# A change to a kernel

A Trainium2 kernel in Tile. Each change is traced through the code before it is run; then its result is given, and at the end why.

## The inputs

From the reference program:

~~~python
D_MODEL = 2048
BATCH = 1
SEQ = 256
DEPTH = 1
N_META = 16
BLOCK = 128
PAD = BLOCK - N_META
EPS = 1e-6
MASK_VALUE = -1e30
FOX_HEADS = 8
FOX_HEAD_DIM = D_MODEL // 16
FOX_WIDTH = FOX_HEADS * FOX_HEAD_DIM
GLA_HEADS = 4
GLA_KEY_WIDTH = D_MODEL // 2
GLA_VAL_WIDTH = D_MODEL
GLA_DK = GLA_KEY_WIDTH // GLA_HEADS
GLA_DV = GLA_VAL_WIDTH // GLA_HEADS
GLA_RANK = 16
GLA_TAU = 16.0
GLA_CHUNK = 64
D_FF = 4 * D_MODEL
SPLITS = (FOX_WIDTH, FOX_WIDTH, FOX_WIDTH, FOX_HEADS,
          GLA_KEY_WIDTH, GLA_KEY_WIDTH, GLA_VAL_WIDTH, GLA_VAL_WIDTH, GLA_RANK,
          D_MODEL, D_MODEL)
D_IN_PROJ = 3 * FOX_WIDTH + FOX_HEADS + 2 * GLA_KEY_WIDTH + 2 * GLA_VAL_WIDTH + GLA_RANK + 2 * D_MODEL
kernel_name = "fox_gla_gated_hybrid_block"
_drawn_inputs = setup_inputs
def setup_inputs(seed: int = 0) -> dict:
    key = jax.random.key(seed)
    ks = jax.random.split(key, 16)
    nrm = lambda k, shape, fan_in: jax.random.normal(k, shape, jnp.float32) * (fan_in ** -0.5)
    gain = lambda k, shape: 1.0 + 0.02 * jax.random.normal(k, shape, jnp.float32)
    return {
        "x": jax.random.normal(ks[0], (BATCH, SEQ, D_MODEL), jnp.float32),
        "meta_tokens": jax.random.normal(ks[1], (N_META, D_MODEL), jnp.float32),
        "norm_mix_g": gain(ks[2], (DEPTH, D_MODEL)),
        "w_in": nrm(ks[3], (DEPTH, D_MODEL, D_IN_PROJ), D_MODEL),
        "b_forget": jax.random.uniform(ks[4], (DEPTH, FOX_HEADS), jnp.float32, 1.0, 5.0),
        "w_alpha2": nrm(ks[5], (DEPTH, GLA_RANK, GLA_KEY_WIDTH), GLA_RANK),
        "b_alpha": 0.01 * jax.random.normal(ks[6], (DEPTH, GLA_KEY_WIDTH), jnp.float32),
        "gla_norm_g": gain(ks[7], (DEPTH, GLA_VAL_WIDTH)),
        "w_o_fox": nrm(ks[8], (DEPTH, FOX_WIDTH, D_MODEL), FOX_WIDTH),
        "w_o_gla": nrm(ks[9], (DEPTH, GLA_VAL_WIDTH, D_MODEL), GLA_VAL_WIDTH),
        "w_out": nrm(ks[10], (DEPTH, D_MODEL, D_MODEL), D_MODEL),
        "norm_mlp_g": gain(ks[11], (DEPTH, D_MODEL)),
        "w_ff1": nrm(ks[12], (DEPTH, D_MODEL, D_FF), D_MODEL),
        "w_ff2": nrm(ks[13], (DEPTH, D_FF, D_MODEL), D_FF),
        "final_norm_g": gain(ks[14], (D_MODEL,)),
    }
def setup_inputs(seed=0):
    import zlib
    import numpy as np
    out = dict(_drawn_inputs(seed))
    spreads = {}
    factors = {'norm_mix_g': 3.667,
     'b_alpha': 8.0,
     'gla_norm_g': 8.0,
     'norm_mlp_g': 11.643,
     'final_norm_g': 7.759}
    for name, (base, spread) in spreads.items():
        noise = np.random.default_rng([zlib.crc32(name.encode()), seed]).standard_normal(out[name].shape)
        drawn = base * np.exp(spread * noise) if base else spread * noise
        out[name] = __import__('jax').numpy.asarray(drawn.astype(out[name].dtype))
    for name, factor in factors.items():
        out[name] = (out[name] * factor).astype(out[name].dtype)
    return out
~~~

## The kernel

This version passes the check below. Parts that the changes do not touch are left out, as marked.

~~~python
from contextlib import ExitStack, nullcontext
import concourse.bass as bass
import concourse.tile as tile
from concourse import mybir
from concourse._compat import with_exitstack
F32 = mybir.dt.float32
F32R = mybir.dt.float32r
BF16 = mybir.dt.bfloat16
I32 = mybir.dt.int32
AF = mybir.ActivationFunctionType
ALU = mybir.AluOpType
AX = mybir.AxisListType
PSUM = bass.MemoryType.PSUM
P = 128
D = 2048
KT = D // P
NM = 16
NT = 256
NA = NM + NT
# ... lines 20 to 25 left out
NG = 4
MASKED = -1e30
BIG = 3.0e38
RAW = 5
NL = 4
# ... lines 31 to 36 left out
def stream():
# ... lines 38 to 59 left out
    for g in range(NG):
# ... lines 61 to 64 left out
def trunk(ctx: ExitStack, tc: tile.TileContext, hT, w_small, w_all, consts, w_alpha2, out):
    nc = tc.nc
    serial = [0]
    def nm(s):
        serial[0] += 1
        return f"{s}_{serial[0]}"
    const = ctx.enter_context(tc.tile_pool(name="const", bufs=1))
    keep = ctx.enter_context(tc.tile_pool(name="keep", bufs=1))
    wp = ctx.enter_context(tc.tile_pool(name="wp", bufs=5))
    tmp = ctx.enter_context(tc.tile_pool(name="tmp", bufs=2))
    dram = ctx.enter_context(tc.tile_pool(name="dram", bufs=1, space=bass.MemoryType.DRAM))
    pg = ctx.enter_context(tc.tile_pool(name="pg", bufs=3, space=PSUM))
    px = ctx.enter_context(tc.tile_pool(name="px", bufs=5, space=PSUM))
    cum = ExitStack()
    lin = cum.enter_context(tc.tile_pool(name="lin", bufs=1))
    def bank(pool, s):
        return pool.tile([P, 512], F32, tag="bank", name=nm(s))
    waiting = []
    def later(n, fn):
        waiting.append([n, fn])
    def issued():
        for e in list(waiting):
            e[0] -= 1
            if e[0] <= 0:
                waiting.remove(e)
                e[1]()
    def flush():
        while waiting:
            issued()
    chunk = [0]
    HK = KT // 2
    def pair(meta=False, low=False):
        n = HK * P
        w = wp.tile([P, 2 * n + 64], F32R, tag="w", name=nm("w"))
        a, b = (0, 20) if meta else (56, 56) if low else (24, 24)
        return [w[:, at : at + n].rearrange("p (k m) -> p k m", m=P) for at in (a, n + b)]
    def weight_half(c, i, hi=None, meta=False, low=False):
        raw = wp.tile([P, HK * P], F32, tag="raw", name=nm("raw"), bufs=RAW)
        upper, lo = pair(meta, low)
        if hi is None:
            hi = upper
        def step(k0, n):
            k = slice(k0, k0 + n)
            cols = slice(k0 * P, (k0 + n) * P)
            nc.sync.dma_start(raw[:, cols], w_all[c][:, i * HK * P + cols.start : i * HK * P + cols.stop])
            r = raw.rearrange("p (k m) -> p k m", m=P)[:, k, :]
            copied = nc.scalar.copy(hi[:, k, :], r).ins
            return copied, nc.vector.tensor_tensor(lo[:, k, :], r, hi[:, k, :].bitcast(F32), op=ALU.subtract).ins
        return hi, lo, step
    def next_weights(keep_hi=None, meta=False, low=False):
        c = chunk[0]
        chunk[0] += 1
        parts = []
        for i in range(2):
            hi, lo, step = weight_half(c, i, None if keep_hi is None else keep_hi[:, HK * i : HK * (i + 1), :], meta, low)
            copied = step(0, HK)
            parts.append((hi, lo))
        made(*copied)
        return lambda k: (parts[k // HK][0][:, k % HK, :], parts[k // HK][1][:, k % HK, :])
    behind = []
    def made(copied, cut, units=2):
        for e in list(behind):
            e[0] -= units
            if e[0] <= 0:
# ... lines 129 to 154 stand in the diff
        return x.rearrange("p o t -> p (o t)")
    def mac2(ps, hi, lo, x, first, last):
        nc.tensor.matmul(steps(ps), hi, steps(row(x)), start=first, stop=False)
        nc.tensor.matmul(steps(ps[:, 0:NT]), lo, steps(x[:, 0, :]), start=False, stop=last)
    def mac3(ps, hi, lo, k, first, last):
        if hi is not None:
            nc.tensor.matmul(steps(ps[:, X_LO]), hi, steps(x_lo[:, k]), start=first, stop=False, skip_group_check=True)
        if lo is not None:
            nc.tensor.matmul(steps(ps[:, 0:NA]), lo, steps(x_hi[:, k]), start=False, stop=last and hi is None, skip_group_check=True)
        if hi is not None:
            nc.tensor.matmul(steps(ps[:, 0:NA]), hi, steps(x_hi[:, k]), start=False, stop=last, skip_group_check=True)
    def gemm2(w, x, k0=0, nk=KT, pool=None, last=None):
        ps = bank(pool or pg, "ps")
        for k in range(nk):
            hi, lo = w(k0 + k)
            if last is None or k < nk - 1:
                mac2(ps, hi, lo, x[:, k], k == 0, k == nk - 1)
            else:
                nc.tensor.matmul(steps(ps), hi, steps(row(x[:, k])), start=False, stop=False)
# ... lines 174 to 195 stand in the diff
        n = 4 * NT
        for t, r in enumerate(rows):
            nc.vector.transpose(both[:, 0:n].rearrange("p (i t j r) -> p t i j r", i=4, t=2, r=32)[:, t],
                                r().rearrange("p j (i s) -> p i j s", i=4, s=32))
        there = far or dram.tile([P, n], F32, tag="there", name=nm("there"), bufs=2)
        def away():
            for c in range(4):
                nc.scalar.dma_start(there.rearrange("(i s) (c e) -> c s i e", i=4, c=4)[c],
                                    both[32 * c : 32 * c + 32, 0:n].rearrange("s (i e) -> s i e", i=4))
        behind.append([slots[0], away])
        if reload:
            behind.append([slots[0], reload])
        if far is None:
            back = both[:, n:]
            behind.append([slots[1], lambda: nc.scalar.dma_start(back, there)])
            behind.append([slots[2], lambda: then(returned(back))])
    def returned(back):
        return back.rearrange("p (c t j r) -> p j t c r", c=4, t=2, r=32)
    def turned_parts(dst, b, back):
        for t in range(2):
            hi, lo = (dst[:, 4 * b : 4 * b + 4, o, P * t : P * t + P].rearrange("p j (c r) -> p j c r", r=32)
                      for o in range(2))
            split_to(hi, lo, back[:, :, t])
    def gemm_all(w):
        ps = bank(pg, "psa")
        for k in range(KT):
            hi, lo = w(k)
            mac3(ps, hi, lo, k, k == 0, k == KT - 1)
        join(ps)
        issued()
        return ps
    def join(ps):
        b = tmp.tile([P, NM], F32, tag="join", name=nm("join"))
        nc.scalar.copy(b, ps[:, NA : NA + NM])
        nc.vector.tensor_tensor(ps[:, 0:NM], ps[:, 0:NM], b, op=ALU.add)
    def total(ps, t=None):
        b = tmp.tile([P, NT], F32, tag="evb", name=nm("evb"), bufs=1)
        nc.scalar.copy(b, ps[:, NT:512])
        if t is None:
            t = tmp.tile([P, NT], F32, tag="evt", name=nm("evt"), bufs=4)
        nc.vector.tensor_tensor(t, ps[:, 0:NT], b, op=ALU.add)
        return t
    def split_to(dst_hi, dst_lo, src):
        nc.scalar.copy(dst_hi, src)
        nc.vector.tensor_tensor(dst_lo, src, dst_hi.bitcast(F32), op=ALU.subtract)
    def split(pool, tag, src, bufs=None):
        kw = {} if bufs is None else {"bufs": bufs}
        hi = pool.tile(list(src.shape), F32R, tag=tag + "h", name=nm(tag + "h"), **kw)
        lo = pool.tile(list(src.shape), F32R, tag=tag + "l", name=nm(tag + "l"), **kw)
        split_to(hi, lo, src)
        return hi, lo
    def three(out, lhs, rhs, first, last):
        nc.tensor.matmul(out, lhs[0], rhs[0], start=first, stop=False)
        nc.tensor.matmul(out, lhs[0], rhs[1], start=False, stop=False)
        nc.tensor.matmul(out, lhs[1], rhs[0], start=False, stop=last)
# ... lines 251 to 254 left out
    def halves(n):
        return [scratch[0].tile([P, NA], F32R, tag=t, name=nm(t), bufs=1)[:, 0:n] for t in ("csh", "csl")]
    def root_of_sums(y, ps, part, v, scale):
        hi, lo = halves(y.shape[-1])
        split_to(hi, lo, part)
        nc.tensor.matmul(ps, ones_r[:, 0:P], hi, start=True, stop=False)
        nc.tensor.matmul(ps, ones_r[:, 0:P], lo, start=False, stop=True)
        root(y, ps, v, part, scale)
    def root(y, ps, v, r, scale):
        nc.vector.tensor_scalar(v, ps, scale, EPS, op0=ALU.mult, op1=ALU.add)
        nc.vector.tensor_scalar(r.bitcast(I32), v.bitcast(I32), 1, None, op0=ALU.logical_shift_right)
        nc.vector.tensor_scalar(y.bitcast(I32), r.bitcast(I32), -1.0, 1597463007.0, op0=ALU.mult, op1=ALU.add)
        for _ in range(3):
            nc.vector.tensor_tensor(r, y, y, op=ALU.mult)
            nc.vector.scalar_tensor_tensor(r, r, -0.5, v, op0=ALU.mult, op1=ALU.mult)
            nc.vector.scalar_tensor_tensor(y, r, 1.5, y, op0=ALU.add, op1=ALU.mult)
    def operand(pool, name, nk=KT, at=0, **kw):
        t = pool.tile([P, at + nk * 2 * NT], F32R, name=nm(name), **kw)
        return t[:, at:].rearrange("p (k o t) -> p k o t", o=2, t=NT)
    h = keep.tile([P, KT, NA + 3], F32, tag="h", name="h")
    ROW = 576
    x_row = keep.tile([P, 0 + KT * ROW + 24], F32R, tag="s1", name="x")[:, 0 : 0 + KT * ROW].rearrange(
# ... lines 277 to 279 left out
    X_LO = slice(NM, NM + NA)
# ... lines 281 to 283 left out
    room = keep.tile([P, KT * 2 * NT + 64], F32, tag="s2", name="room")
# ... lines 285 to 300 left out
    warm = bank(px, "warm")
    first_ps = [bank(pg if c < 3 else px, "ps") for c in range(NF)]
    sqs = [take(4, NA) for _ in range(2)]
    acc = take(4, NA)
    meta = take(KT, NM)
    def first_weights(c0, n, k0):
        raw = wp.tile([P, HK * P], F32, tag="raw", name=nm("raw"), bufs=RAW)
        hi, lo = pair()
        r, hi, lo = (t[:, 0 : 2 * n * P].rearrange("p (c k m) -> p c k m", k=2, m=P)
                     for t in (raw, hi.rearrange("p k m -> p (k m)"), lo.rearrange("p k m -> p (k m)")))
        def load(c, m):
            return nc.sync.dma_start(r[:, c : c + m], w_all[c0 + c : c0 + c + m, :, k0 * P : (k0 + 2) * P].rearrange(
                "c p (k m) -> p c k m", m=P))
        def cut(c, m, ks=slice(0, 2)):
            cs = slice(c, c + m)
            i = nc.scalar.copy(hi[:, cs, ks], r[:, cs, ks])
            nc.vector.tensor_tensor(lo[:, cs, ks], r[:, cs, ks], hi[:, cs, ks].bitcast(F32), op=ALU.subtract)
            return i.ins
        return hi, lo, load, cut
    def load_h(eng, k0, n):
        eng.dma_start(h[:, k0 : k0 + n, :], hT[:, k0 : k0 + n, :])
    def square(q):
        sq = acc if q == 0 else sqs[q % 2]
        nc.scalar.activation(sq, h[:, 4 * q : 4 * q + 4, 0:NA], AF.Square)
        if q:
            nc.vector.tensor_tensor(acc, acc, sq, op=ALU.add)
    stages = {}
    def load_stage(s, part):
        c0, n = ((0, 4), (4, 3))[part]
        w = first_weights(c0, n, 2 * s)
        stages.setdefault(s, []).append(w)
# ... lines 332 to 337 left out
    for cols in (NT, NT, NT, NT):
        nc.tensor.matmul(warm[:, 0:cols], ones[:, 0:P], ones[:, 0:cols], start=True, stop=True)
# ... lines 340 to 343 left out
    for s in range(KT // 2):
        if s + 3 < KT // 2:
            with tc.issue_after(load_stage(s + 3, 0).ins):
                load_h(nc.sync, 2 * s + 6, 2)
            last = load_stage(s + 3, 1).ins
        wa, wb = stages[s]
        for kk in range(2):
            k = 2 * s + kk
            nc.scalar.activation(x_hi[:, k], h[:, k, 0:NA], AF.Identity, scale=gain(0, k))
            nc.vector.scalar_tensor_tensor(x_lo[:, k, 0:NT], h[:, k, NM:NA], gain(0, k),
                                           x_hi[:, k, NM:].bitcast(F32), op0=ALU.mult, op1=ALU.subtract)
            xm = meta[:, k, :]
            nc.gpsimd.tensor_tensor(xm, h[:, k, 0:NM], gain(0, k).to_broadcast([P, NM]), op=ALU.mult)
            nc.gpsimd.tensor_tensor(x_lo[:, k, NT:], xm, x_hi[:, k, 0:NM].bitcast(F32), op=ALU.subtract)
            if s == 0:
                wa[3](0, 2, slice(kk, kk + 1))
            elif kk == 0:
                for w, n in ((wa, 4), (wb, 3)):
                    copied = w[3](0, n)
        if s == 0:
            wa[3](2, 2)
            for kk in range(2):
                copied = wb[3](0, 3, slice(kk, kk + 1))
        at = [(w[0][:, c], w[1][:, c]) for w, n in ((wa, 4), (wb, 3)) for c in range(n)]
        def products(c, k, part):
            hi, lo = at[c][0][:, k % 2, :], at[c][1][:, k % 2, :]
            ps, st, sp = first_ps[c], k == 0, k == KT - 1
            if c == NF - 1:
                mac3(ps, hi if part == 0 else None, lo if part else None, k, st, sp and part == 1)
            elif part == 0:
                nc.tensor.matmul(steps(ps), hi, steps(row(x[:, k])), start=st, stop=False)
            else:
                nc.tensor.matmul(steps(ps[:, 0:NT]), lo, steps(x[:, k, 0]), start=False, stop=sp)
        if s < KT // 2 - 1:
            groups = [range(4), range(4, NF)] if s else [range(2), range(2, 4), range(4, NF)]
            order = [(c, 2 * s + kk, part) for g in groups for kk in range(2) for part in range(2) for c in g]
        else:
            order = [(c, 2 * s + kk, part) for c in range(NF) for kk in range(2) for part in range(2)]
        for o in order:
            products(*o)
        if s in (3, 5, 6, 7):
            with tc.issue_after(copied):
                square((3, 5, 6, 7).index(s))
    chunk[0] = NF
    nc.gpsimd.memset(wa2, 0.0)
    with tc.issue_after(last):
# ... lines 390 to 393 left out
    nc.vector.tensor_tensor(acc[:, 0:2, :], acc[:, 0:2, :], acc[:, 2:4, :], op=ALU.add)
    nc.vector.tensor_tensor(acc[:, 0, :], acc[:, 0, :], acc[:, 1, :], op=ALU.add)
    small = []
    for i in range(2):
        w = pair(meta=True)[0]
        nc.gpsimd.memset(w.bitcast(F32), 0.0)
        ws = wsm[:, HK * i : HK * (i + 1), :]
        nc.scalar.copy(w[:, :, 0:40], ws)
        nc.vector.tensor_tensor(w[:, :, 64:104], ws, w[:, :, 0:40].bitcast(F32), op=ALU.subtract)
        small.append(w)
    rb = keep.tile([P, NA], F32, tag="rb", name="rb")
    def norm1():
        root_of_sums(rb, bank(px, "prb")[:, 0:NA], acc[:, 0, :], acc[:, 1, :], 1.0 / D)
    rbt = rb[:, NM:NA]
    ga = lin.tile([P, NA], F32R, name="ga")
    nc.gpsimd.memset(ga.bitcast(F32), 0.0)
    both = take(NA)
    fc = take(NA)[32:40]
    eb_all = lin.tile([P, 8, NT], F32, name="eb_all")
    ends = lin.tile([P, 8, 5], F32, name="ends")
    en_all = lin.tile([P, 8, NA], F32, name="en_all")
    def decays(hd):
        pz = bank(px, "pz"), bank(px, "pz")
        wst = halves(NT)[0]
        nc.scalar.copy(wst, wa2[:, 2 * P * hd : 2 * P * (hd + 1)])
        nc.vector.tensor_tensor(wst[64:80], wa2[64:80, 2 * P * hd : 2 * P * (hd + 1)], wst[64:80].bitcast(F32),
                                op=ALU.subtract)
# ... lines 421 to 440 left out
        nc.vector.tensor_tensor(four, four, half.unsqueeze(3).to_broadcast([P, 2, 4, C]), op=ALU.subtract)
# ... lines 442 to 472 left out
    def padded(pool, name, cols, dtype=F32):
# ... lines 474 to 489 left out
    def gla_head(hd, sg, ready=None):
# ... lines 491 to 547 left out
        def turn(i, vT):
            if not pv:
                pv.extend(bank(px, s) for s in ("p0", "p1"))
            cols = slice(P * i, P * (i + 1))
            nc.tensor.transpose(pv[0][:, cols], vT[:, 0:P], ident)
            nc.tensor.transpose(pv[1][:, cols], vT[:, P : 2 * P], ident)
            if i == 3:
                p2 = bank(px, "p2")[:, 0:P]
                nc.tensor.transpose(p2, vg, ident)
                split_to(*v0, pv[0])
                nc.scalar.copy(v1, pv[1])
                nc.scalar.copy(vz, p2)
# ... lines 560 to 569 left out
        def outputs():
# ... lines 571 to 573 left out
            parts = [(slice(P * n, P * (n + 1)), pos[n // 2][:, NT * (n % 2) : NT * (n % 2 + 1)], n % 2) for n in range(4)]
# ... lines 575 to 609 left out
    att = cum.enter_context(tc.tile_pool(name="att", bufs=1, reuse_waits="tile"))
# ... lines 611 to 615 left out
    ps = bank(pg, "psa")
# ... lines 617 to 645 left out
    late = branches.enter_context(tc.tile_pool(name="late", bufs=1, reuse_waits="tile"))
    of = operand(late, "of", FOX_H, at=24)
    fox = ExitStack()
    att = fox.enter_context(tc.tile_pool(name="fox", bufs=2, reuse_waits="tile"))
# ... lines 650 to 661 left out
    def fox_head(hd):
        fk = att.tile([P, NA], F32, tag="fk", name=nm("fk"))
        fq = att.tile([P, NT], F32, tag="fq", name=nm("fq"))
        ps = gemm_all(next_weights(meta=True))
# ... lines 666 to 694 left out
        ps = gemm_all(next_weights(meta=True))
# ... lines 696 to 713 left out
        def turn_p():
            pt = bank(px, "pt")
# ... lines 716 to 740 left out
        def fill_corners(pu, vz, pz):
            nc.tensor.matmul(pu[:, 2 * P : 3 * P], vz, pz, start=True, stop=True)
            nc.vector.tensor_tensor(og4, og4, pu[:, 2 * P : 3 * P].rearrange("p (h c q) -> p h c q", c=2, q=NM),
                                    op=ALU.add)
            hi, lo = (of[:, hd - 3 : hd + 1, o, :].rearrange("p h (c q) -> p h c q", q=P)[:, :, :, P - NM :]
                      for o in range(2))
            split_to(hi, lo, og4)
# ... lines 748 to 754 left out
    def token_sums(dst, src, temp):
# ... lines 756 to 758 left out
        nc.vector.tensor_tensor(c, src(0, 1), src(1, 1), op=ALU.add)
        nc.vector.tensor_tensor(s3, src(0, 0), src(0, 1), op=ALU.subtract)
        nc.vector.tensor_tensor(d, c, src(0, 0), op=ALU.subtract)
        nc.vector.tensor_tensor(s4, src(1, 0), d, op=ALU.subtract)
        split_to(dst[:, :, :, 0, :], dst[:, :, :, 1, :], v)
    def gate(**kw):
        t = total(gemm2(next_weights(), x, **kw))
        nc.gpsimd.tensor_tensor(t, t, rbt, op=ALU.mult)
        s = late.tile([P, NT], F32, tag="gate", name=nm("gate"), bufs=5)
        nc.scalar.activation(s, t, AF.Sigmoid)
        return s
    x_end = late.tile([P, NT + 64], F32R, name="x_end")[:, 32 : 32 + NT]
    nc.scalar.copy(x_end, x[:, KT - 1, 0, :])
    r1_row = late.tile([P, 6], F32, name="r1")
    r1 = r1_row[:, 0:2]
    line1 = dram.tile([1, NT], F32, name="line1")
# ... lines 775 to 777 left out
    s_x = keep.tile([P, 16 * P + 64], F32R, tag="h", name="s_x")[:, SX_AT : SX_AT + 16 * P].rearrange(
        "p (s k o m) -> p s k o m", k=2, o=2, m=P)
    gains = r1_row[:, 2:6].unsqueeze(2)
    v4, v4s = (wp.tile([P, HK * P], F32, tag="raw", name=nm("raw"), bufs=RAW) for _ in range(2))
# ... lines 782 to 784 left out
    nc.vector.tensor_tensor(v4, v4, gains.to_broadcast([P, 4, NT]), op=ALU.mult)
    v4 = v4.rearrange("p k (t c r) -> p k t c r", t=2, r=32)
    token_sums(s_x, lambda i, t: v4[:, 2 * i : 2 * i + 2, t], v4s)
    ahead = [gate(last=x_end if i == 4 else None) for i in range(5)]
# ... lines 789 to 791 left out
    mp = mix.enter_context(tc.tile_pool(name="mix", bufs=1, reuse_waits="tile"))
    yf = mp.tile([P, 4, NT], F32, name="yf")
    def fetched(c0, k0, hold=None, pairs=False):
        if hold:
            raw = hold_pool[0].tile([P, HK * P], F32, tag=hold, name=nm(hold))
        else:
            raw = wp.tile([P, HK * P], F32, tag="raw", name=nm("raw"), bufs=RAW)
        cols = slice(k0 * P, (k0 + 2) * P)
        if pairs:
            for c in range(2):
                nc.sync.dma_start(raw[:, HK * P // 2 * c : HK * P // 2 * (c + 1)].rearrange("p (h e) -> p h e", h=2),
                                  w_all[c0 + c].rearrange("p (h e) -> p h e", h=2)[:, :, cols])
            return raw
        nc.sync.dma_start(raw.rearrange("p (c k m) -> p c k m", k=2, m=P),
                          w_all[c0 : c0 + 4, :, cols].rearrange("c p (k m) -> p c k m", m=P))
        return raw
    def cut(raw, low=False):
        hi, lo = (t.rearrange("p k m -> p (k m)").rearrange("p (k c m) -> p k c m", k=2, m=P) for t in pair(low=low))
        r = raw.rearrange("p (c k m) -> p k c m", k=2, m=P)
        copied = nc.scalar.copy(hi, r).ins
        made(copied, nc.vector.tensor_tensor(lo, r, hi.bitcast(F32), op=ALU.subtract).ins, 1)
        return [t.rearrange("p k c m -> p k (c m)") for t in (hi, lo)]
    def less(dst, a, b):
        tc.keep_in_program_order(nc.vector.tensor_tensor(dst, a, b, op=ALU.subtract))
    hold_pool = [None]
    def product_into(ps, xs, w, start=False):
        for k in range(2):
            hi, lo = w[0][:, k, :], w[1][:, k, :]
            xh, xl = xs(k, 0), xs(k, 1)
            for i, (l, r) in enumerate(((xh, hi), (xh, lo), (xl, hi))):
                nc.tensor.matmul(steps(ps), l, steps(r), start=start and k == 0 and i == 0, stop=False,
                                 skip_group_check=True)
    def tokens(x, t, k0):
        return lambda k, o: x[:, k0 + k, o, P * t : P * t + P]
    def pair_of(f1, x, sums, evict, even, by_rows=False, low=False):
        f2 = f1 + 4
        pools = dict(x=px, v=px, y=pg, z=pg) if low else dict(x=px, v=px, y=px, z=px) if even else dict(
            x=pg, v=pg, y=pg, z=px)
        banks, got = {}, {}
        def bk(n):
            if n not in banks:
                banks[n] = bank(pools[n], "b" + n)
# ... lines 834 to 836 left out
        def own(t, k0):
            return tokens(x, t, k0)
        def split_of(raw):
            return cut(raw, low)
        def summed(i):
            return lambda k, o: sums[:, i, k, o, :]
        def plain(f, k0):
            w = split_of(fetched((f1, f2)[f], k0))
            for t in (0, 1):
                product("yxzv"[2 * f + t], own(t, k0), w)
        def held():
            got["b"], got["c"] = fetched(f2, 0, "hb"), fetched(f2, 2, "hc")
        def step1():
            r11 = fetched(f1, 0)
            w = split_of(r11)
            got["a"] = hold_pool[0].tile([P, HK * P], F32, tag="ha", name=nm("ha"))
            less(got["a"], got["b"], r11)
            product("x", own(0, 0), w, True)
            nc.scalar.copy(bk("y"), bk("x"))
        def step2():
            w = split_of(got["a"])
            less(got["a"], got["c"], got["a"])
            product("v", summed(0), w, True)
            got["m5"] = hold_pool[0].tile([P, 512], F32, tag="m5", name=nm("m5"))
            nc.scalar.copy(got["m5"], bk("v"))
        def step3():
            w = split_of(got["a"])
            less(got["b"], got["c"], got["b"])
            product("x", summed(1), w)
            nc.vector.tensor_tensor(bk("z"), bk("x"), got["m5"], op=ALU.add)
        def step4():
            product("x", summed(2), split_of(got["b"]))
            nc.vector.tensor_tensor(bk("v"), bk("x"), got["m5"], op=ALU.add)
        def step5():
            product("z", summed(3), split_of(got["c"]))
        def step6():
            r21 = fetched(f1, 2)
            w = split_of(r21)
            less(got["a"], r21, got["a"])
# ... lines 876 to 880 left out
        if by_rows:
            order = [(f, k) for k0 in (4, 8) for f in (0, 1) for k in (k0, k0 + 2)]
# ... lines 883 to 885 left out
        def rest(f, k0):
            plain(f, k0)
            if k0 == KT - 2:
                out(f)
        return [held, step1, step2, step3, step4, step5, step6, step7], [lambda e=e: rest(*e) for e in order]
    A0 = chunk[0]
    def columns():
        hold_pool[0] = mp
        waiting_rows, far, made_s = {}, [], {}
        def lone(b, which, k0):
            key = (which, b)
            if k0 == 0:
                waiting_rows[key] = [bank(pg if which == "gla" else px, which), bank(px, which)]
            src, c0 = (og, A0 + 14 * b) if which == "gla" else (of, A0 + 14 * b + 12)
            w = cut(fetched(c0, k0, pairs=which == "fox"), True)
            for t, ps in enumerate(waiting_rows[key]):
                product_into(ps, tokens(src, t, k0), w, k0 == 0)
            if which == "fox" and k0 == 6:
                joined(b)
        def gated(b, f, pt):
            g = "gf"[f]
            u = made_s[b, g] = mp.tile([P, 2, 512], F32, tag="s" + g, name=nm("s" + g))
            for t, ps in enumerate(pt):
                nc.scalar.activation(u[:, t, :], ps, AF.Sigmoid, scale=r1[:, t : t + 1])
            if g == "g":
                for t, ps in enumerate(waiting_rows["gla", b]):
                    nc.vector.tensor_tensor(u[:, t, :], ps, u[:, t, :], op=ALU.mult)
        def joined(b):
            sf, sg = made_s[b, "f"], made_s[b, "g"]
            for t, ps in enumerate(waiting_rows["fox", b]):
                nc.vector.tensor_tensor(sf[:, t, :], ps, sf[:, t, :], op=ALU.mult)
            for t in range(2):
                nc.vector.tensor_tensor(sf[:, t, :], sf[:, t, :], sg[:, t, :], op=ALU.add)
            far.append(dram.tile([P, 4 * NT], F32, tag="far", name=nm("far"), bufs=3))
            turn([lambda t=t: cells(sf[:, t, :]) for t in range(2)], None, sg.rearrange("p t f -> p (t f)"),
                 far=far[b], slots=(8,))
        made_pairs = [pair_of(A0 + 14 * b + 4, x, s_x, lambda f, pt, b=b: gated(b, f, pt), True, low=True)
# ... lines 923 to 927 left out
            work += [lambda b=b, k=k: lone(b, "fox", k) for k in range(0, KT // 2, 2)]
        at = {}
        for n, i in enumerate((-1, 1, 3, 5, 7, 9, 10, 12)):
            at.setdefault(i, []).append(made_pairs[0][0][n])
        for b in (1, 2):
            for n, i in enumerate((-3, -2, 0, 2, 3, 4, 6, 7)):
                at.setdefault(24 * b + i, []).append(made_pairs[b][0][n])
        for run in at[-1]:
            run()
        for i, run in enumerate(work):
            run()
            for step in at.get(i, []):
                step()
            issued()
        chunk[0] += 42
        backs = [mp.tile([P, 4 * NT], F32, tag=t, name=nm("back")) for t in ("ha", "hb", "hc")]
        for b in (0, 1):
            nc.scalar.dma_start(backs[b], far[b])
        behind.append([11, lambda: nc.scalar.dma_start(backs[2], far[2])])
        return backs
    backs = columns()
    residual[0] = keep.tile([P, KT, NA + 3], F32, tag="h", name="h2")
    def reload_h(k0):
        nc.sync.dma_start(residual[0][:, k0 : k0 + 4, :], hT[:, k0 : k0 + 4, :])
    for j0 in (12, 14):
        gates = ahead[0:4] if j0 == 12 else [ahead[4]] + [gate() for _ in range(3)]
        w = next_weights()
        reload_h(2 * (j0 - 12))
        reload_h(2 * (j0 - 12) + 8)
        for j in range(2):
            t = total(gemm2(w, of, k0=8 * j, nk=8))
            nc.vector.tensor_tensor(gates[2 * j], gates[2 * j], t, op=ALU.mult)
        for j in range(2):
            t = total(gemm2(next_weights(), og))
            nc.vector.tensor_tensor(t, gates[2 * j + 1], t, op=ALU.mult)
            nc.vector.tensor_tensor(yf[:, j0 - 12 + j, :], gates[2 * j], t, op=ALU.add)
    y = operand(keep, "y", at=16, tag="s1")
    for b, back in enumerate(backs):
        turned_parts(y, b, returned(back))
    for j in range(12, KT):
        split_to(y[:, j, 0, :], y[:, j, 1, :], yf[:, j - 12, :])
    mix.close()
    branches.close()
    gat = ctx.enter_context(tc.tile_pool(name="gat", bufs=2, reuse_waits="tile"))
# ... lines 972 to 979 stand in the diff
            nc.scalar.activation(sq, ht[:, j, :], AF.Square)
            nc.gpsimd.tensor_tensor(acc, acc, sq, op=ALU.add)
    def add_residual(j, ps):
        b = tmp.tile([P, NT], F32, tag="evb", name=nm("evb"), bufs=1)
        nc.scalar.copy(b, ps[:, NT:512])
        nc.vector.tensor_tensor(ht[:, j, :], ps[:, 0:NT], ht[:, j, :], op=ALU.add)
        nc.vector.tensor_tensor(ht[:, j, :], ht[:, j, :], b, op=ALU.add)
    fast = ExitStack()
    fp = fast.enter_context(tc.tile_pool(name="fast", bufs=1, reuse_waits="tile"))
    def turn_tile():
        return gat.tile([P, KT * P], F32, tag="o", name=nm("turn"))
    def sums_tile(name):
        t = fp.tile([P, 16 * P + 64], F32R, name=name)
        return t[:, SUMS_AT : SUMS_AT + 16 * P].rearrange("p (s k o m) -> p s k o m", k=2, o=2, m=P)
    s_x2, s_a = sums_tile("s_x2"), sums_tile("s_a")
    gained = turn_tile()
    kept = dram.tile([P, KT * NT], F32, name="kept")
    a_box = {}
    def operand_a(g):
        if g not in a_box:
            a_box[g] = operand(keep, "a", at=48, tag="s1")
# ... lines 1001 to 1011 stand in the diff
    def blocks():
        ff[0] += 8
        return ff[0] - 8
    coming = pairs()
    first_pair = next(coming)
    acc2 = gat.tile([P, NT], F32, tag="acc", name="acc2", bufs=1)
    eps = gat.tile([P, 1], F32, name="eps", bufs=1)
    nc.gpsimd.memset(eps, EPS)
    for j in range(KT):
        add_residual(j, gemm2(next_weights(), y))
# ... lines 1022 to 1028 stand in the diff
            g4 = gained[:, 0 : 4 * NT].rearrange("p (j t c r) -> p j t c r", j=4, t=2, r=32)
            token_sums(s_x2, lambda i, t: g4[:, 2 * i : 2 * i + 2, t], gained[:, 4 * NT :])
        if j == 3:
            tc.keep_in_program_order(nc.scalar.preload_act_table_set("natural_log_exp_and_others"))
            steps_now, rest_now = first_pair[1]()
        if j in (3, 5, 8, 11):
            for step in {3: slice(0, 1), 5: slice(1, 3), 8: slice(3, 5), 11: slice(5, 7)}[j], :
                for run in steps_now[step]:
                    run()
        if j % 4 == 3:
# ... lines 1039 to 1045 stand in the diff
    nc.gpsimd.memset(unit.bitcast(F32), 1.0)
    def norm2():
        hi, lo = parts[:, 0:NT], parts[:, NT:]
        split_to(hi, lo, acc2)
        v = gat.tile([P, 2], F32, name="r2v", bufs=1)
        ps = bank(px, "pn")
        for t in range(2):
            for n, part in enumerate((hi, lo)):
                nc.tensor.matmul(steps(ps[:, NT * t : NT * t + NT]), part[:, P * t : P * t + P], steps(unit[:, 0:NT]),
                                 start=(t == 0 and n == 0), stop=(t == 1 and n == 1), skip_group_check=True)
        nc.vector.tensor_copy(v, ps[:, 0 : 2 * NT : NT])
        nc.scalar.activation(r2, v, AF.Ln, scale=1.0 / D, bias=eps)
        nc.scalar.activation(r2, r2, AF.Exp, scale=-0.5)
        nc.vector.tensor_scalar(v, v, 1.0 / D, EPS, op0=ALU.mult, op1=ALU.add)
        r = gat.tile([P, 2], F32, name="r2r", bufs=1)
# ... lines 1061 to 1077 stand in the diff
            nc.scalar.activation(u[:, t, :], pt[t], AF.Relu, scale=r2[:, t : t + 1])
            nc.scalar.activation(u[:, t, :], u[:, t, :], AF.Square)
            return cells(u[:, t, :])
        def ready(back):
# ... lines 1082 to 1088 stand in the diff
        for r, ps in zip(rs, pt):
            if g == 0:
# ... lines 1091 to 1107 stand in the diff
    while rest_now:
        key, make = next(coming, (None, None))
        steps_next, rest_next = make() if make else ([], [])
        at = {1: (0, 3, 4, 5, 6, 8, 9, 10), 2: (0, 1, 2, 3, 4, 5, 7, 9)}.get(index % 4, (0, 2, 3, 4, 5, 7, 9, 10))
        if index == 0:
            steps_now[7]()
        for i, run in enumerate(rest_now):
            run()
            if index == 0 and i == 2:
# ... lines 1117 to 1134 stand in the diff
        "p (n k m) -> p n k m", k=KT, m=P)
    ends = []
    def lower(n):
        j, ps = KT - NL + n, bank(pg if n < 2 else px, "ps")
        w = next_weights(whi[:, n], low=True)
        for k in range(KT):
            nc.tensor.matmul(steps(ps[:, 0:NT]), w(k)[1], steps(a[:, k, 0, :]), start=(k == 0), stop=(k == KT - 1))
        ends.append((j, w, ps))
    def half(t0, between, within=None):
        tok = slice(t0, t0 + P)
        sqs = []
        for n in range(NL):
            if t0 == 0:
                lower(n)
            j, w, ps = ends[n]
            for k in range(KT):
                if within and n == NL - 1 and k == 4:
                    ahead = within()
                elif not (within and n == NL - 1 and k > 4):
                    ahead = None
                with tc.issue_after(ahead) if ahead else nullcontext():
                    nc.tensor.matmul(ps[:, NT:], w(k)[0], a[:, k, :, tok], start=(k == 0), stop=(k == KT - 1))
            between[n]()
            if t0 == 0:
                nc.vector.tensor_tensor(ht[:, j, :], ps[:, 0:NT], ht[:, j, :], op=ALU.add)
            for t in (ps[:, NT : NT + P], ps[:, NT + P :]):
                nc.vector.tensor_tensor(ht[:, j, tok], t, ht[:, j, tok], op=ALU.add)
            sq = tail.tile([P, P], F32, tag="sq", name=nm("sq"), bufs=4)
            nc.scalar.activation(sq, ht[:, j, tok], AF.Square)
            nc.scalar.activation(ht[:, j, tok], ht[:, j, tok], AF.Identity, scale=gain(2, j))
            if n < NL - 2:
                nc.gpsimd.tensor_tensor(acc[:, tok], acc[:, tok], sq, op=ALU.add)
            else:
                sqs.append(sq)
        return sqs
    pn = [bank(px, "pn3") for _ in range(2)]
    box = {}
    def row(i, sqs):
        tok = slice(P * i, P * (i + 1))
        sums = pn[i][:, 0:P]
        parts = [acc[:, tok], *sqs]
        for n, part in enumerate(parts):
            mm = nc.tensor.matmul(sums, ones[:, 0:P], part, start=(n == 0), stop=(n == len(parts) - 1))
        v, y, r = (tail.tile([P, P], F32, tag=t, name=nm(t)) for t in ("fv", "fy", "fr"))
        nc.scalar.activation(y, sums, AF.Ln, scale=1.0 / D, bias=eps)
        nc.scalar.activation(y, y, AF.Exp, scale=-0.5)
        nc.vector.tensor_scalar(v, sums, 1.0 / D, EPS, op0=ALU.mult, op1=ALU.add)
        nc.vector.tensor_tensor(r, y, y, op=ALU.mult)
        nc.vector.scalar_tensor_tensor(r, r, -0.5, v, op0=ALU.mult, op1=ALU.mult)
        def last(out):
            nc.vector.scalar_tensor_tensor(out, r, 1.5, y, op0=ALU.add, op1=ALU.mult)
            return out
        box[i] = last
        return mm.ins
    def finish(i):
        tok = slice(P * i, P * (i + 1))
        r_ps = box[i](pn[i][:, P : 2 * P])
        r_sb = box[i](tail.tile([P, P], F32, tag="r", name=nm("r_half")))
        o = gat.tile([P, KT, P], F32, tag="o", name=nm("o"))
        def scale(eng, j0, n, r):
            js = slice(j0, j0 + n)
            eng.tensor_tensor(o[:, js, :], ht[:, js, tok], r.unsqueeze(1).to_broadcast([P, n, P]), op=ALU.mult)
# ... lines 1197 to 1213 left out
    sqs = half(0, [none] * NL)
    sqs1 = half(P, [lambda: box.update(mm=row(0, sqs))] + [none] * (NL - 1), lambda: (finish(0), box["mm"])[1])
    row(1, sqs1)
    finish(1)
def kernel(**inputs):
# ... lines 1219 to 1231 left out
    blocks = stream()
    w_all = np.empty((len(blocks), P, D), f32)
    for i, (name, c, r) in enumerate(blocks):
        m = mats[name]
        dst = w_all[i].reshape(P, KT, P)
# ... lines 1237 to 1253 left out
    arrays = {
        "hT": np.ascontiguousarray(kxm(np.concatenate([hT, gains], axis=1))),
        "w_small": np.ascontiguousarray(kxm(small)),
        "w_all": w_all,
# ... lines 1258 to 1269 left out
~~~

## The check

Each version is built for the chip and then run in the instruction-level simulator with its race detector on. The run must end, and the outputs must be finite and agree with the reference within bounds. A version can fail by a data race, a semaphore race, a deadlock, NaN or inf, wrong values, a read of memory that it has not written, or a refusal by the build. The simulator fills memory that was never written with NaN and refuses most reads of bytes that still belong to an earlier tile. Tile gives a tile its slot at its first write; tiles of one tag take their slots in the order in which the code first writes them, while other ready work may be reordered; a deadlock over slots is found when the kernel is built.

## Change 1, to the kernel above

~~~diff
--- before.py
+++ after.py
@@ -129,26 +129,6 @@
                 behind.remove(e)
                 with tc.issue_after(copied), tc.issue_after(cut):
                     e[1]()
-    def wide_weights(c0, q, low=False, pairs=False):
-        k0 = 4 * q
-        parts = []
-        for i in range(2):
-            raw = wp.tile([P, HK * P], F32, tag="raw", name=nm("raw"), bufs=RAW)
-            hi, lo = (t.rearrange("p k m -> p (k m)").rearrange("p (k c m) -> p k c m", k=2, m=P) for t in pair(low=low))
-            r = raw.rearrange("p (c k m) -> p c k m", k=2, m=P)
-            cols = slice((k0 + 2 * i) * P, (k0 + 2 * i + 2) * P)
-            if pairs:
-                for c in range(2):
-                    nc.sync.dma_start(raw[:, HK * P // 2 * c : HK * P // 2 * (c + 1)].rearrange("p (h e) -> p h e", h=2),
-                                      w_all[c0 + c].rearrange("p (h e) -> p h e", h=2)[:, :, cols])
-            else:
-                nc.sync.dma_start(r, w_all[c0 : c0 + 4, :, cols].rearrange("c p (k m) -> p c k m", m=P))
-            r = r.rearrange("p c k m -> p k c m")
-            copied = nc.scalar.copy(hi, r).ins
-            less = nc.vector.tensor_tensor(lo, r, hi.bitcast(F32), op=ALU.subtract).ins
-            parts.append([t.rearrange("p k c m -> p k (c m)") for t in (hi, lo)])
-        made(copied, less)
-        return lambda k: tuple(t[:, k % 2, :] for t in parts[k % 4 // 2])
     def steps(ap):
         return ap.rearrange("p (i a e) -> p a i e", a=4, e=4)
     def row(x):
@@ -174,22 +154,6 @@
                 nc.tensor.matmul(steps(ps[:, 0:NT]), lo, steps(last), start=False, stop=True)
         issued()
         return ps
-    def token_rows(x, n, between=None, nk=KT, **kw):
-        pts = [[bank(px, "pt") for _ in range(2)] for _ in range(n)]
-        for i, q in [(i, q) for i in range(n) for q in range(nk // 4 - 1)] + [(i, nk // 4 - 1) for i in range(n)]:
-            w = wide_weights(chunk[0] + 4 * i, q, **kw)
-            for k in range(4 * q, 4 * q + 4):
-                hi, lo = w(k)
-                for t, ps in enumerate(pts[i]):
-                    xh, xl = (x[:, k, o, P * t : P * t + P] for o in range(2))
-                    nc.tensor.matmul(steps(ps), xh, steps(hi), start=(k == 0), stop=False)
-                    nc.tensor.matmul(steps(ps), xh, steps(lo), start=False, stop=False)
-                    nc.tensor.matmul(steps(ps), xl, steps(hi), start=False, stop=(k == nk - 1))
-                if between and k == 9:
-                    between()
-        chunk[0] += 4 * n * nk // KT
-        issued()
-        return pts
     def cells(ap):
         return ap.rearrange("p (j m) -> p j m", m=P)
     def turn(rows, then, both, far=None, slots=(10, 12, 14), reload=None):
@@ -972,8 +936,8 @@
     scratch[0] = gat
     ht = residual[0][:, :, NM:NA]
     x2 = operand(keep, "x2", at=24, tag="s2")
-    def square_sum(j, acc):
-        if j == 0:
+    def square_sum(acc, j, first):
+        if first:
             nc.scalar.activation(acc, ht[:, j, :], AF.Square)
         else:
             sq = gat.tile([P, NT], F32, tag="hsq", name=nm("hsq"))
@@ -1001,11 +965,10 @@
         return a_box[g]
     def pairs():
         for g in range(NG):
+            for p in range(2):
+                yield (g, p), lambda: pair_of(blocks(), x2, s_x2, lambda f, pt, g=g, p=p: hidden(
+                    operand_a(g), 2 * p + f, pt, p + f == 0), p == 0)
             for p in range(1 if g == NG - 1 else 2):
-                yield (g, p), lambda: pair_of(blocks(), x2, s_x2, lambda f, pt, g=g, p=p: hidden(
-                    operand_a(g), 2 * p + f, pt, (7, 10, 13) if (g, f) == (NG - 1, 1) else (7, 11, 14) if p + f == 0 else (7, 11, 15),
-                    g < NG - 1 and p + f == 0), p == 0)
-            for p in range(0 if g == NG - 1 else 2):
                 yield None, lambda: pair_of(blocks(), operand_a(g), s_a, lambda f, pt, g=g, p=p: gathered(g, 2 * p + f, pt), p == 0, p == 0)
     hold_pool[0] = fp
     ff = [chunk[0] + KT]
@@ -1022,7 +985,7 @@
         nc.scalar.activation(x2[:, j, 0, :], ht[:, j, :], AF.Identity, scale=gain(1, j))
         nc.vector.scalar_tensor_tensor(x2[:, j, 1, :], ht[:, j, :], gain(1, j),
                                        x2[:, j, 0, :].bitcast(F32), op0=ALU.mult, op1=ALU.subtract)
-        square_sum(j, acc2)
+        square_sum(acc2, j, j == 0)
         if j < 4:
             nc.vector.tensor_scalar(gained[:, NT * j : NT * (j + 1)], ht[:, j, :], gain(1, j), None, op0=ALU.mult)
         if j == 3:
@@ -1039,7 +1002,6 @@
             nc.scalar.dma_start(kept[:, NT * (j - 3) : NT * (j + 1)].rearrange("p (j t) -> p j t", t=NT),
                                 ht[:, j - 3 : j + 1, :])
     r2 = gat.tile([P, 2], F32, name="r2", bufs=1)
-    r2b = keep.tile([P, NT], F32, tag="rb", name="r2b")
     ones_tile = turn_tile().bitcast(F32R)
     parts = ones_tile[:, PARTS_AT : PARTS_AT + 2 * NT]
     unit = ones_tile[:, PARTS_AT + 1024 + 16 : PARTS_AT + 1024 + 16 + 2 * NT]
@@ -1061,17 +1023,7 @@
         nc.vector.tensor_tensor(r, r2, r2, op=ALU.mult)
         nc.vector.scalar_tensor_tensor(r, r, -0.5, v, op0=ALU.mult, op1=ALU.mult)
         nc.vector.scalar_tensor_tensor(r2, r, 1.5, r2, op0=ALU.add, op1=ALU.mult)
-    def spread():
-        line = dram.tile([1, NT], F32, name="line")
-        nc.gpsimd.dma_start(line.rearrange("o (t p) -> p (o t)", t=2), r2)
-        nc.gpsimd.dma_start(r2b, line.to_broadcast([P, NT]))
-    def relu2(a, f, ps):
-        t = total(ps)
-        nc.vector.scalar_tensor_tensor(t, t, 0.0, r2b, op0=ALU.max, op1=ALU.mult)
-        s = gat.tile([P, NT], F32, tag="hsq", name=nm("asq"))
-        nc.vector.tensor_tensor(s, t, t, op=ALU.mult)
-        split_to(a[:, f, 0, :], a[:, f, 1, :], s)
-    def hidden(a, b, pt, slots, summed=False):
+    def hidden(a, b, pt, summed):
         both = turn_tile()
         u = both[:, 4 * NT :].rearrange("p (t f) -> p t f", t=2)
         def part(t):
@@ -1082,7 +1034,7 @@
             turned_parts(a, b, back)
             if summed:
                 token_sums(s_a, lambda i, t: back[:, 2 * i : 2 * i + 2, t], both[:, 0 : 8 * P])
-        turn([lambda t=t: part(t) for t in range(2)], ready, both, slots=slots)
+        turn([lambda t=t: part(t) for t in range(2)], ready, both, slots=(7, 11, 14 if summed else 15))
     def gathered(g, b, pt):
         js = slice(4 * b, 4 * b + 4)
         rs = [ht[:, js, P * t : P * t + P] for t in range(2)]
@@ -1091,17 +1043,22 @@
                 nc.scalar.copy(r, cells(ps))
             else:
                 nc.vector.tensor_tensor(r, cells(ps), r, op=ALU.add)
-        if g < NG - 2:
+        if g != (NG - 1 if b < 2 else NG - 2):
             return
         def add(back):
             for t in range(2):
                 r = ht[:, js, P * t : P * t + P].rearrange("p j (c r) -> p j c r", r=32)
-                nc.gpsimd.tensor_tensor(r, r, back[:, :, t], op=ALU.add)
+                nc.vector.tensor_tensor(r, r, back[:, :, t], op=ALU.add)
+            if b < 2:
+                for i in range(4):
+                    behind.append([1 + i, lambda j=4 * b + i: normed(j)])
         def reload():
             nc.scalar.dma_start(ht[:, js, :], kept[:, 4 * b * NT : 4 * (b + 1) * NT].rearrange("p (j t) -> p j t", t=NT))
-        turn([lambda r=r: r for r in rs], add, turn_tile(), slots=(8, 11, 14), reload=reload)
+        turn([lambda r=r: r for r in rs], add, turn_tile(), slots=((6, 9, 12), (6, 8, 10), (8, 11, 14), (8, 11, 14))[b], reload=reload)
+    sums_begun = []
     def normed(j):
-        square_sum(j, acc)
+        square_sum(acc, j, not sums_begun)
+        sums_begun.append(j)
         nc.scalar.activation(ht[:, j, :], ht[:, j, :], AF.Identity, scale=gain(2, j))
     acc = gat.tile([P, NT], F32, tag="acc", name="acc3", bufs=1)
     index = 0
@@ -1117,18 +1074,13 @@
                 norm2()
             if i in at and steps_next:
                 steps_next[at.index(i)]()
-        if index == 1:
-            spread()
         issued()
         rest_now, index = rest_next, index + 1
     a = operand_a(NG - 1)
     chunk[0] = ff[0]
     fast.close()
     tail = ctx.enter_context(tc.tile_pool(name="tail", bufs=2, reuse_waits="tile"))
-    hidden(a, 2, *token_rows(x2, 1), slots=(5, 8, 10))
-    for f in range(12, KT):
-        relu2(a, f, gemm2(next_weights(low=True), x2))
-    for j in range(KT - NL):
+    for j in range(8, KT - NL):
         add_residual(j, gemm2(next_weights(low=True), a))
         normed(j)
     whi = keep.tile([P, 8 + NL * KT * P + 56], F32R, tag="s2", name="whi_last")[:, 40 : 40 + NL * KT * P].rearrange(
~~~

### Trace

1. The diff, in order.
 - `wide_weights` and `token_rows` are removed; they used `raw`, `w` and `px` banks.
 - `square_sum` takes `(acc, j, first)`.
 - `pairs()` yields two hidden pairs for every `g`, then two gathered pairs, but one when `g == NG - 1`.
 - The `acc2` call is adapted.
 - `r2b` (tag `rb`), `spread` and `relu2` are removed.
 - `hidden` loses its `slots` argument and uses `(7, 11, 14 if summed else 15)`.
 - `gathered` turns blocks 0 and 1 at `g == 3` and blocks 2 and 3 at `g == 2`. The add moves to `nc.vector`, and `normed` is queued on `behind`.
 - `normed` uses `sums_begun`.
 - The tail drops the late hidden blocks and loops `range(8, KT - NL)`.

2. `square_sum` and removed names. Both callers pass `(acc, j, first)`. The only readers of `r2b` were `spread` and `relu2`, both gone. `r2` is still read per partition by `scale=r2[:, t : t + 1]`. No dangling name shows in the printed lines.

3. Weight order. Does the unchanged `stream()` still match? For g = 3 the old code took 8 blocks for the first hidden pair, then 4 in `token_rows`, 4 in `relu2`, 12 for j = 0..11 and 4 in `lower`. The new code takes 8 hidden, 8 hidden, 8 gathered (j = 0..7), 4 for j = 8..11 and 4 in `lower`. The count and sequence agree: 32 blocks each. `chunk[0] = ff[0]` resumes after 24. Closed.

4. Generator closures. `make` runs straight after `next(coming)`, and `first_pair[1]()` runs while the generator is paused at (0, 0). The outer lambda's late `g` and `p` are therefore current, and the inner lambda binds them. There are 4 + 4 + 4 + 3 = 15 pairs, indices 0 to 14. Indices 12 and 13 are hidden for g = 3; index 14 is gathered with p = 0.

5. Residual coverage. Blocks 0 and 1 (j = 0..7) gather g = 0..3 and turn at g = 3. Blocks 2 and 3 gather g = 0..2 and turn at g = 2, then j = 8..11 take g = 3 from `add_residual` and j = 12..15 from `lower` and `half`. Each product is counted once. The vector add has three SBUF operands on all partitions, which is legal.

6. `normed` timing. Does every queued call fire before `row(0, sqs)`? `made` subtracts 1 per `cut` and 2 per `next_weights`. In index 14, block 0 goes out at its f = 0 `k0 == 14`. If the two f = 1 cuts follow, its slots become (4, 7, 10), and block 1 enters at (6, 8, 10). The third entries fire on the fifth `next_weights`, in `lower(0)`. The `normed` entries 1..4 fire on the sixth and seventh. All precede `row`. The first `normed` in code is j = 8, which starts `acc`; later calls add. Closed.

7. The hidden slots are the other timing. The question is whether `turned_parts(a, b, back)` for block 3 writes `a[:, 12:16]` before a gathered pair reads it. The relevant lines are `behind.append([slots[2], lambda: then(returned(back))])` and, in `plain`, `product("yxzv"[2 * f + t], own(t, k0), w)`. `own` reads `x[:, k0 + k, o, ...]`, with x being `operand_a(g)`.

8. A middle trip, g = 0. Block 3 goes out at the end of index 1 with last slot 15. Index 2 is gathered with `by_rows`: its first 8 items are k0 = 4, 6 and 8, 10 for both f, by `for k0 in (4, 8) for f in (0, 1) for k in (k0, k0 + 2)`. The first item on k0 = 12 can be no earlier than i = 8.
 Before i = 8 there are 8 cuts from the rest items. The table `2: (0, 1, 2, 3, 4, 5, 7, 9)` also runs `held` and step1 to step6 of index 3, and each numbered step calls `split_of` once. That gives 8 + 6 = 14 units. The cut of item 8 is the fifteenth, and it fires `ready` inside `split_of`, before that item's `product`. The slot 15 is met exactly, with nothing to spare.

9. The last trip, index 14. `next(coming, (None, None))` is exhausted, so `steps_next` is `[]` and `if i in at and steps_next` never runs a step. The loop contains no other `made` call: `norm2` and `steps_now[7]()` belong to index 0. Block 3 of g = 3 leaves at the end of index 13, where table `1: (0, 3, 4, 5, 6, 8, 9, 10)` has no step after i = 11.
 Before item 8 there are 8 units, and its cut makes 9. At 9 units only `away` (7) has fired. The load into `back` waits for 11 and the split into `a` for 15. Items 8 to 11 bring the count to 12 at most. The fifteenth unit arrives in the tail, on the second `next_weights` (12 + 2 + 2 = 16).

10. Could left-out lines alter this? The end of the `by_rows` order is left out, but only k0 = 12 and 14 remain for two f, at most four items. With all four counted, 12 is still below 15. A delay in the unseen `out` would only postpone the append. The steps of index 14 ran during index 13, before block 3 was queued, so they add nothing.

11. What do those matmuls read? `operand_a(3)` is a new tile of tag `s1` in `keep`, with `bufs=1`, over the bytes of the g = 2 tile. Its blocks 0 to 2 are written by their turns, but no instruction traced earlier writes `a[:, 12:16]` of this tile. Dependencies follow code order, so the write traced later cannot feed the earlier read; it becomes an ordered overwrite after it. The bytes still hold the g = 2 operand. The simulator refuses such a read.

12. Further consequence: `gemm2(next_weights(low=True), a)` for j = 8 evaluates only one `next_weights`, so its products also precede the write of `a[:, 12:16]`. Block 2 has more units behind it: its slots count through the end of index 13 as well as index 14.

13. Forecast. The weight order, residual split and `normed` queue hold. The fixed slot 15 depends on six cuts from a following pair, and index 14 has none. The early read of `a[:, 12:16]` is fixed by code order on every schedule, so it comes first as a read of another tile's bytes. If that were allowed, the stale g = 2 values would give wrong sums.

Verdict before the run: it reads memory that it has not written, or goes out of bounds (chance of passing: 5 in 100).

### Result

The version read memory that it had not written, or went out of bounds.

~~~text
RuntimeError: Attempt to read data for sbuf tensor a_1775_12726 (id: 1528) accessed memory that's potentially conflicting with
  - a_1598_11466 (line 236, id: 1373)
~~~

## Trying a fix

Steps 9 and 11 found this fault. `a_1775_12726`, the tile read, is the g = 3 operand; `a_1598_11466`, the conflicting tile, is the g = 2 operand on the same `s1` bytes. Block 3's third slot must fall to at most 9 units.

~~~diff
--- before.py
+++ after.py
@@ -968,5 +968,5 @@
             for p in range(2):
                 yield (g, p), lambda: pair_of(blocks(), x2, s_x2, lambda f, pt, g=g, p=p: hidden(
-                    operand_a(g), 2 * p + f, pt, p + f == 0), p == 0)
+                    operand_a(g), 2 * p + f, pt, p + f == 0, (g, p, f) == (NG - 1, 1, 1)), p == 0)
             for p in range(1 if g == NG - 1 else 2):
                 yield None, lambda: pair_of(blocks(), operand_a(g), s_a, lambda f, pt, g=g, p=p: gathered(g, 2 * p + f, pt), p == 0, p == 0)
@@ -1024,5 +1024,5 @@
         nc.vector.scalar_tensor_tensor(r, r, -0.5, v, op0=ALU.mult, op1=ALU.mult)
         nc.vector.scalar_tensor_tensor(r2, r, 1.5, r2, op0=ALU.add, op1=ALU.mult)
-    def hidden(a, b, pt, summed):
+    def hidden(a, b, pt, summed, final):
         both = turn_tile()
         u = both[:, 4 * NT :].rearrange("p (t f) -> p t f", t=2)
@@ -1035,5 +1035,6 @@
             if summed:
                 token_sums(s_a, lambda i, t: back[:, 2 * i : 2 * i + 2, t], both[:, 0 : 8 * P])
-        turn([lambda t=t: part(t) for t in range(2)], ready, both, slots=(7, 11, 14 if summed else 15))
+        turn([lambda t=t: part(t) for t in range(2)], ready, both,
+             slots=(4, 6, 8) if final else (7, 11, 14 if summed else 15))
     def gathered(g, b, pt):
         js = slice(4 * b, 4 * b + 4)
~~~

Block 3 of g = 3 now gets its split at the eighth cut of index 14, inside item 7, while `k0 == 12` starts no earlier than item 8. Block 2 likely has 11 units from index 13, so its slot 15 falls at item 3, before item 4 reads `k0 == 8`. That count rests on the left-out order and `step7`. The tail's residual turns, reached by no run yet, are the remaining risk. Chance of passing: 83 in 100.

The patched version passed the check.

The run confirms that block 3's columns are now written before their first read, and that block 2 was in time; the patched version was not run on a chip. The patch cures the fault: block 3's three stages come 3, 5 and 7 units earlier, which leaves two units between one stage and the next in place of four. "must fall to at most 9 units" holds only while index 14 counts its twelve items alone, and while block 3 goes out with the last item of index 13, an order whose lines are left out. Block 2's 11 units rest on the left-out order and `step7`, which the pass does not prove.

## Why change 1 failed

A write queued on `behind` comes in code order only when its units have been counted, by `cut` (one) or `next_weights` (two), and a read traced before it gets what the bytes then hold. Before the change no gathered pair followed the hidden blocks of g = 3, and in the earlier groups the next pair's steps supplied the missing cuts. By the code a chip would multiply stale values (not run).

The trace in hindsight. The forecast was right. Step 9 decided it; step 8 recounts to 8 + 6 + 1 = 15. One sentence of step 2 is false: `spread` wrote `r2b` (it is the destination of `nc.gpsimd.dma_start(r2b, line.to_broadcast([P, NT]))`), so only `relu2` read it; nothing rested on that. Step 11's "Its blocks 0 to 2 are written by their turns" rested on the left-out item order of index 13. The patched version settles it for block 2: it keeps slot 15 there and changes no cut before its read, so block 2 was in time in the failing version too. Step 6's "If the two f = 1 cuts follow" also used the unprinted tail of `by_rows`. Step 12's early read at j = 8 is gone as well, since block 3 is now written within index 14.

To carry over. When a write is queued by a countdown of later work, recount the units for the last trip of the loop, where the following pair that supplied some of them no longer exists, against the first read of the bytes.
